# A change to a kernel

A Trainium2 kernel in raw Bass. Each change is traced through the code before it is run; then its result is given, and at the end why.

## The inputs

From the reference program:

~~~python
D_MODEL = 1024
BATCH = 1
SEQ = 1024
DEPTH = 1
CHUNK = 64
Q_BLOCK = 128
SGU_CHUNK = 128
HEAD_DIM = 64
D_ATTN = D_MODEL // 2
N_ATTN_HEADS = D_ATTN // HEAD_DIM
D_SGU = D_MODEL // 2
SGU_GROUP_DIM = 64
N_SGU_GROUPS = D_SGU // SGU_GROUP_DIM
D_MIX = D_ATTN + D_SGU
D_IN = 3 * D_ATTN + N_ATTN_HEADS + 2 * D_SGU
D_FF = -(-8 * D_MODEL // (3 * 256)) * 256
EPS = 1e-6
CTX_LEN = 256
GRID_W = 64
N_HEADS = 16
N_KV_HEADS = 4
GROUP = N_HEADS // N_KV_HEADS
HEAD_DIM_2 = D_MODEL // N_HEADS
ATTN_WIDTH = N_HEADS * HEAD_DIM_2
KV_WIDTH = N_KV_HEADS * HEAD_DIM_2
WINDOW = 128
ROPE_BASE = 10000.0
CONV_WIDTH = D_MODEL
CONV_SIZE = 3
N_EXPERTS = 16
EXPERT_FF = D_MODEL
CAPACITY_FACTOR = 2
N_MOD = 6
IN_WIDTH = ATTN_WIDTH + 2 * KV_WIDTH + 3 * CONV_WIDTH + 2 * D_MODEL
NEG_INF = -1e30
_drawn_inputs = setup_inputs
def setup_inputs(seed=0):
    out = dict(first_inputs(seed))
    for name, value in second_inputs(seed + 1).items():
        if name != "x":
            out[name + "_2"] = value
    return out
def setup_inputs(seed=0):
    import zlib
    import numpy as np
    out = dict(_drawn_inputs(seed))
    spreads = {}
    factors = {'sgu_ln_g': 4.874,
     'sgu_ln_b': 8.0,
     'ctx_2': 20.699,
     'b_mod_2': 3.038,
     'norm1_g_2': 7.39,
     'attn_sink_2': 8.0,
     'norm2_g_2': 51.621,
     'final_norm_g_2': 7.518,
     'c_ctx_2': 5.181,
     'w_proj_attn_2': 3.121}
    for name, (base, spread) in spreads.items():
        noise = np.random.default_rng([zlib.crc32(name.encode()), seed]).standard_normal(out[name].shape)
        drawn = base * np.exp(spread * noise) if base else spread * noise
        out[name] = jnp.asarray(drawn.astype(out[name].dtype))
    for name, factor in factors.items():
        out[name] = (out[name] * factor).astype(out[name].dtype)
    return out
~~~

## The kernel

This version passes the check below. Parts that the changes do not touch are left out, as marked.

~~~python
from contextlib import ExitStack
import numpy as np
import concourse.bass as bass
from concourse import mybir
F32 = mybir.dt.float32
F32R = mybir.dt.float32r
U32 = mybir.dt.uint32
ALU = mybir.AluOpType
ACT = mybir.ActivationFunctionType
AX = mybir.AxisListType
KB = 256
EPS = 1e-6
NEG = -1.0e30
NT = 8
# ... lines 15 to 49 left out
class Marks:
    def __init__(self, new_sem):
        self.new_sem, self.sems, self.count, self.value = new_sem, {}, {}, {}
    def sem(self, name):
        name = SEM_OF.get(name, name)
        if name not in self.sems:
            self.sems[name] = self.new_sem("s_" + name.strip("~"))
# ... lines 57 to 62 left out
    def then_inc(self, sem, by):
        return self
class Engine:
    def __init__(self, name, e, marks):
        self.name, self.e, self.marks, self.seen = name, e, marks, {}
        self.turn, self.freed, self.kept = 0, [None] * 8, ()
    def did(self, name, *key):
        return self._counted(name, key, 1)
    def landed(self, name, *key):
        return self._counted(name, key, 16)
    def named(self, name, *key):
        self.marks.value[(name, *key)] = self.marks.counted(name)
# ... lines 75 to 79 left out
    def wait_ge(self, name, *key):
        m = self.marks
        if self.e is None:
            return
        value = m.value[(name, *key)] if key or name[-1] != "~" else m.counted(name)
        sem = m.sem(name)
        if self.seen.get(sem.name, 0) < value:
            self.e.wait_ge(sem, value)
            self.seen[sem.name] = value
# ... lines 89 to 95 left out
    def take(self, b, *freed_by):
        if self.freed[b]:
            self.wait_ge(*self.freed[b])
        self.freed[b] = freed_by
    def matmul(self, o, l, r, first, last, **k):
        return Unsent() if self.e is None else self.e.matmul(o, l, r, start=first, stop=last, **k)
    def transpose(self, o, i, ident):
        return Unsent() if self.e is None else self.e.transpose(o, i, ident)
    def activation(self, o, i, fn, **k):
        return Unsent() if self.e is None else self.e.activation(o, i, fn, **k)
    def tensor_tensor(self, o, a, b, op):
        return Unsent() if self.e is None else self.e.tensor_tensor(o, a, b, op)
# ... lines 108 to 110 left out
        return Unsent() if self.e is None else self.e.scalar_tensor_tensor(out=o, in0=a, scalar=s, in1=b, op0=op0, op1=op1)
    def tensor_tensor_reduce(self, **k):
        return Unsent() if self.e is None else self.e.tensor_tensor_reduce(**k)
# ... lines 114 to 131 left out
    def max(self, o, i):
        return Unsent() if self.e is None else self.e.max(o, i)
# ... lines 134 to 140 left out
        return Unsent() if self.e is None else self.e.dma_start(o, i, accum_op=ALU.add)
# ... lines 142 to 151 left out
def wrows(w, c0, n, k0=0, nk=8):
    return w[k0 * 128:(k0 + nk) * 128, c0:c0 + n].rearrange("(k p) n -> p k n", p=128)
def tile128(i):
    return slice(i * 128, (i + 1) * 128)
# ... lines 156 to 163 left out
):
    ctx = ExitStack()
    with ctx:
        def sb(name, shape, dt=F32):
# ... lines 168 to 170 left out
        x1_dram, x2_dram, xh_dram, xa_dram, y_dram, sa_dram, sc_dram = (
            nc.dram_tensor(f"{n}_scratch", [1024, 1024], F32, kind="Internal").ap()
# ... lines 173 to 188 left out
        ident = sb("ident", [128, 128])[:]
# ... lines 190 to 192 left out
        PS = ctx.enter_context(nc.psum_tensor("PS", [128, 8, 512], F32))
# ... lines 194 to 200 left out
        def ar(kb, *dims):
            return shaped(piece(AR0 + kb, int(np.prod(dims)), F32), dims)
# ... lines 203 to 212 left out
        def feat(w, c0, n=256, gain=None):
            WT.append(([(whole, wrows(w, c0, n))], 8, n, gain))
        def rows4(w, c0, k0, nk=4, gain=None):
# ... lines 216 to 226 left out
        for c0 in (128, 256, 384):
# ... lines 228 to 230 left out
        for c0 in (2056, 1544):
# ... lines 232 to 234 left out
        for c0 in (0, 512):
# ... lines 236 to 278 left out
        def w_split(n):
            _, nk, cols_, _ = WT[n]
            kb = 16 + 16 * (n % 2) if n < W_O2 + 2 else AR0 + 88 + 16 * (n - W_O2 - 2)
            s, lo = piece(kb, 4096, F32R), 2048 if nk * cols_ > 1024 else 1024
# ... lines 283 to 289 left out
        def w_high(act, n, k0=0, k1=8):
# ... lines 291 to 297 left out
            elif n >= 2:
                act.wait_ge(*w_done.get(n - 2, ("w_low", 0)))
# ... lines 300 to 306 left out
        def w_low(dve, n, k0=0, k1=8):
# ... lines 308 to 324 left out
        bank_of = {}
        def feat_group(pe, n, mt, h, rhs, sem, key, freed_by, ready=None):
            H, L = w_split(n)
            b = pe.bank(*freed_by)
            bank_of[(sem, *key)] = b
# ... lines 330 to 338 left out
        def tok_group(pe, n, i, k0, nk, K, lhs, sem, key, freed_by, wk0=0):
# ... lines 340 to 347 left out
        def ps(sem, *key):
            return PS[:, bank_of.get((sem, *key), 0), :]
        def turn4(pe, src, k0, m, sem, key, freed_by):
            b = pe.bank(*freed_by)
            bank_of[(sem, *key)] = b
# ... lines 353 to 399 left out
        def setup_pool(pool):
            pool.memset(ident, 0.0).then_inc(*pool.did("pool_order~"))
            pool.wait_ge("pool_order~")
            pool.affine_select(out=ident, in_=ident, compare_op=ALU.not_equal, fill=1.0, base=0,
                               pattern=[[-1, 128]], channel_multiplier=1).then_inc(*pool.did("masks", "ident"))
# ... lines 405 to 498 left out
        def setup_pe(pe):
            pe.wait_ge("masks", "ident")
# ... lines 501 to 504 left out
            pe.transpose(PS[:, 7, 128:136], bs[0:8, :], ident[0:8, 0:8]).then_inc(*pe.did("vec_turned"))
# ... lines 506 to 615 left out
        nms, rsum = sm(2, 16), sm(2, 16)
# ... lines 617 to 627 left out
        def scores(b):
            return PS[:, b:b + 2, :].rearrange("p a n -> p (a n)")
# ... lines 630 to 635 left out
        def qk1(pe, s):
# ... lines 637 to 643 left out
            for c0 in range(0, n, 512):
                wd = min(512, n - c0)
                for a in range(2):
                    hp = slice(64 * a, 64 * a + 64)
                    t = pe.matmul(PS[:, score_banks1(s, a)[c0 // 512], 0:wd], q[hp, tile128(i)], k[hp, c0:c0 + wd], True, True,
                                  skip_group_check=True)
# ... lines 650 to 1136 left out
        def mod_add(dve, q):
            c = q // 4
            dve.wait_ge(f"mod_raw{q % 2}", q)
            for k in range(2):
                for j in mod_rows(c):
                    s_ = cc[:, j, 2 * (q % 4) + k:2 * (q % 4) + k + 1]
                    if q % 4 + k == 0:
# ... lines 1144 to 1146 left out
                        dve.tensor_scalar(acc_of(c, j), mraw[q % 2][:, k, :], s_, None, ALU.mult).then_inc(*dve.did("mod_step", c, j))
                    else:
                        dve.wait_ge("mod_step", c, j)
                        dve.scalar_tensor_tensor(acc_of(c, j), mraw[q % 2][:, k, :], s_, acc_of(c, j), ALU.mult, ALU.add).then_inc(
# ... lines 1151 to 1241 left out
        def gu_high(act, c, P):
# ... lines 1243 to 1246 left out
            if P in ("P6", "P7", "P5", "P3"):
                act.wait_ge("gu_sum", c, {"P6": "S2", "P7": "S3", "P5": "S1", "P3": "S4"}[P])
            if m < 8:
                act.wait_ge(*w_done.get(W_O + 2 + m // 4, ("w_low", 0)))
# ... lines 1251 to 1261 left out
        def gu_sums(pool, c):
# ... lines 1263 to 1267 left out
            for S, P, a, b, op in (("S1", "P5", a21, a22, ALU.add), ("S2", "P6", S_of["S1"], a11, ALU.subtract),
# ... lines 1269 to 1273 left out
                if S == "S4":
                    pool.wait_ge("gu_sum", c, "S2")
# ... lines 1276 to 1357 left out
        hs = [tuple(rr(32 + 4 * j + a, 512) for a in (0, 2)) for j in range(4)]
# ... lines 1359 to 1391 left out
        def h_ring_load(sp, j):
# ... lines 1393 to 1397 left out
            sp.dma_start(h_slot[s_], h_block(b, t, 1)).then_inc(*sp.landed(f"h_in{s_}", "d", j))
        def w_ring_load(sp, j):
# ... lines 1400 to 1405 left out
            sp.dma_start(w_slot[s_], w_block(b, t, 1)).then_inc(*sp.landed(f"wd_in{s_}", "d", j))
# ... lines 1407 to 1410 left out
        ASIDE = [("S1", 0), ("S1", 1), ("S1", 2), ("S3", 0), ("S2", 0), ("S2", 1), ("S2", 2), ("T3", 0),
                 ("S3", 1), ("T3", 1), ("S3", 2), ("T3", 2)]
        SUM_AT = {("T1", 0): 4, ("T1", 1): 5, ("T1", 2): 11, ("S1", 0): 13, ("S1", 1): 17, ("S1", 2): 21, ("S3", 0): 25,
                  ("S2", 0): 28, ("S2", 1): 31, ("S2", 2): 34, ("T3", 0): 38, ("S3", 1): 42, ("T3", 1): 43,
                  ("S3", 2): 46, ("T3", 2): 47}
        places_aside = [dU3, shaped(piece(8, 2048, F32), (4, 512))]
        def aside_load(sp, S, c):
# ... lines 1418 to 1422 left out
            src = w_block("B12", t0, m) if S == "T3" else h_block({"S1": "A22", "S2": "A11", "S3": "A21"}[S], t0, m)
# ... lines 1424 to 1453 left out
        def down_sp(sp):
            sp.wait_ge("gu_acc", 21, "P7")
            for c, (t0, m) in enumerate(CHUNKS):
# ... lines 1457 to 1492 left out
        def ffn_pe(pe):
            gu_product(pe, 0, "P1")
            gu_product(pe, 1, "P1")
            pe.kept = early = (bank_of["gu_acc", 1, "P1"],)
# ... lines 1497 to 1501 left out
            pe.kept += (bank_of["gu_acc", 0, "P5"],)
# ... lines 1503 to 1505 left out
            pe.kept += (bank_of["gu_acc", 0, "P7"],)
# ... lines 1507 to 1521 left out
        def down_pe(pe):
            for P in DN_ORDER:
                added = P in ("P2", "P3")
                for t in range(11):
                    n = dn_step(P, t)
                    (ah, al), (bh, bl) = hs[n % 4], ws[n % 4]
                    pe.wait_ge("h_low", n, "B")
                    for i in range(4):
                        b = dn_bank(P, i)
                        if t == 0:
                            pe.take(b, *(("dn_s1", i) if P == "P1" else ("x2_half", DN_TAKEN[P], i)))
                        mm3(pe, PS[:, b, :], (ah[:, tile128(i)], al[:, tile128(i)]), (bh, bl), t == 0 and not added, t == 10,
                            **(dict(skip_group_check=True) if added else {})).then_inc(*pe.did("dn_acc", n, i))
                    if P == "P3" and 2 <= t < 6:
                        _, a, k0 = md_parts[t - 2]
                        pe.wait_ge("cx_shifted", a)
                        pe.turn = t - 2
                        turn4(pe, cx[:, a, :], k0, 4, "md_turned", ("c", a, k0), ("md_low", md_no["c", a, k0]))
            pe.turn = 0
# ... lines 1541 to 1574 left out
        def dn_source(n, x):
            P, t = DN_ORDER[n // 11], n % 11
            if x == "A":
                if P in ("P5", "P6", "P3"):
                    return s_all[:, t, :], added({"P5": "S1", "P6": "S2", "P3": "S4"}[P], t)
# ... lines 1580 to 1591 left out
        def dn_highs(act, n):
            for x, ring in (("A", hs), ("B", ws)):
# ... lines 1594 to 1603 left out
        def dn_lows(dve, n):
            for x, ring in (("A", hs), ("B", ws)):
# ... lines 1606 to 1616 left out
        def dn_sum(dve, S, c):
# ... lines 1618 to 1621 left out
            if S == "T1":
                v, ready = ring_rows(W_AT, "P1", w_ring, "wd_in", c)
                out_, a, b, op = tv, v, tv, ALU.subtract
                ready.append((CT_IN[c],))
            elif S == "S1":
                out_, a, b, op, ready = sv, sv, aside, ALU.add, []
            elif S == "S2":
# ... lines 1629 to 1741 left out
        def h2_mean(dve, h):
            s4 = slice(4 * h, 4 * h + 4)
# ... lines 1744 to 1845 left out
        def ffn_pool(pool):
# ... lines 1847 to 1861 left out
            for i in range(4, NT):
# ... lines 1863 to 1878 left out
        def down_pool(pool):
# ... lines 1880 to 1905 left out
            for i in range(4, NT):
# ... lines 1907 to 1910 left out
        kc, vc, v2, k2 = ar(128, 2, 256), ar(130, 2, 256), ar(132, 8, 256), ar(144, 2, 1024)
        cosT, sinT = ar(68, 1024), ar(72, 1024)
        SB = {"S1": ar(64, 4, 128), "S2": ar(66, 4, 128), "S3": ar(124, 4, 128), "S4": ar(126, 4, 128)}
# ... lines 1914 to 1920 left out
        md_no = {(*t, k0): 2 * n + k0 // 4 for n, t in enumerate(md_tiles) for k0 in (0, 4)}
# ... lines 1922 to 2004 left out
        def kc_pe(pe, mt):
            H, L = w_split(W_K2)
            b = pe.bank("kc_out_v" if mt else "kc_out_a")
            bank_of["kc_acc", mt] = b
# ... lines 2009 to 2014 left out
        def v2_pe(pe, n):
            H, L = w_split(W_V2)
            b = pe.bank(*v2_out(n))
            bank_of["v2_acc", n] = b
# ... lines 2019 to 2041 left out
        ST_SUM = {"P6": "S2", "P7": "S3", "P5": "S1", "P3": "S4"}
# ... lines 2043 to 2065 left out
        def st_sums(e, c):
            if c == NST or e.name != ("DVE" if c else "POOL"):
# ... lines 2068 to 2073 left out
            for S, P, a, b, op in (("S1", "P5", a21, a22, ALU.add), ("S2", "P6", SB["S1"], a11, ALU.subtract),
                                   ("S3", "P7", a11, a21, ALU.subtract), ("S4", "P3", a12, SB["S2"], ALU.subtract)):
                if c:
                    e.wait_ge("w_low", W_ST + c - 1, P)
                if S == "S2":
                    e.wait_ge(st_sum(c), c, "S1")
                if S == "S4":
                    e.wait_ge(st_sum(c), c, "S2")
                e.tensor_tensor(SB[S], a, b, op).then_inc(*e.did(st_sum(c), c, S))
        def st_high(act, c, P):
# ... lines 2084 to 2090 left out
            else:
                act.wait_ge(*w_done.get(W_K2 if ST_PLACE[P] >= 32 else W_V2, ("w_low", 0)))
# ... lines 2093 to 2107 left out
        def st_product(pe, c, P):
            H, L = st_split(P)
            Bh, Bl = XB[ST_B[P]]
            if P == "P2":
                bank_of["st_acc", c, P] = bank_of["st_acc", c, "P1"]
                pe.wait_ge("st_s1", c)
            elif P == "P3":
                bank_of["st_acc", c, P] = bank_of["st_acc", c, "P5"]
                pe.wait_ge("st_up", c, "22")
            else:
                bank_of["st_acc", c, P] = pe.bank(*{"P1": ("st_c11", c), "P6": ("st_up", c, "U2"), "P7": ("st_up", c, "U3"),
# ... lines 2119 to 2121 left out
            for k in range(4):
                t = mm3(pe, ps("st_acc", c, P), (H[:, k, :], L[:, k, :]), (Bh[:, k, :], Bl[:, k, :]),
                        k == 0 and P not in ("P2", "P3"), k == 3, **(dict(skip_group_check=True) if P in ("P2", "P3") else {}))
# ... lines 2125 to 2228 left out
        def conv_taps(dve, m, step):
            y = yb[m % 2]
            w0, w1, w2_ = (vecT[:, V_CW + 8 * s_ + m:V_CW + 8 * s_ + m + 1] for s_ in range(3))
# ... lines 2232 to 2279 left out
        def second_sp(sp):
            w_load(sp, W_ST)
            w_load(sp, W_ST + 1)
            for i in range(NT):
# ... lines 2284 to 2293 left out
            sp.dma_start(k2, q_dram[1024:1280, :].rearrange("(k p) n -> p k n", p=128)).then_inc(*sp.landed("k_in"))
# ... lines 2295 to 2305 left out
            for i in range(4, NT):
                q_load(sp, i)
        def second_pe(pe):
# ... lines 2309 to 2330 left out
            pe.kept = (bank_of["st_acc", 0, "P1"], bank_of["st_acc", 0, "P5"])
# ... lines 2332 to 2335 left out
            pe.kept = (bank_of["st_acc", 0, "P5"], bank_of["st_acc", 0, "P7"])
# ... lines 2337 to 2345 left out
            pe.turn = 0
        def second_act(act):
# ... lines 2348 to 2351 left out
            act.activation(kc[:, 0, :], ps("kc_acc", 0)[:, 0:256], ACT.Copy).then_inc(*act.did("kc_out_a"))
# ... lines 2353 to 2394 left out
            for c in range(1, NST):
# ... lines 2396 to 2410 left out
                if c == LAST:
                    for k in range(4):
                        y_high(act, 0, k)
# ... lines 2414 to 2417 left out
        def second_dve(dve):
# ... lines 2419 to 2430 left out
            dve.tensor_copy(kc[:, 1, :], ps("kc_acc", 1)[:, 0:256]).then_inc(*dve.did("kc_out_v"))
# ... lines 2432 to 2476 left out
            for c in range(1, NST):
# ... lines 2478 to 2512 left out
                if c == LAST:
                    y_low(dve, 0, 0)
                    y_low(dve, 0, 1)
                st_c12(dve, c)
        def second_pool(pool):
            pool.dma_start(sinkr, attn_sink_2[0].rearrange("a b -> (a b)").partition_broadcast(128)).then_inc(*pool.landed("sink_in"))
# ... lines 2519 to 2530 left out
            for c in range(NST):
# ... lines 2532 to 2542 left out
                if kind == "g":
                    gate_store(pool, j, *((0, 0) if c == 0 else (1, 1)))
                    gate_store(pool, j, *((1, 1) if c == 0 else (0, 0)))
                    if c == LAST:
                        mix_masks(pool)
                    gate_store(pool, j, 1, 0)
# ... lines 2549 to 2555 stand in the diff
        q2t = ar(0, 8, 8, 128)
        yl_raw = [ar(76, 8, 512), ar(92, 8, 512)]
        yl_of = [rr(76, 8, 512), rr(92, 8, 512)]
        yh_at = [64, 66, 124, 126, 108, 110, 112, 114, 116, 118, 120, 122, 68, 70, 72, 74]
        yh = [rr(kb, 512) for kb in yh_at]
        gs = [ar(57, 512), ar(59, 512)]
        pcb = [ar(140, 512), ar(142, 512)]
        NS2 = 64
        NFILL = 64
        def q2_of(i):
            return q2t[:, (i + 4) % 8]
        def q_load(sp, i):
            sp.dma_start(q2_of(i), q_dram[0:1024, tile128(i)].rearrange("(k p) n -> p k n", p=128)).then_inc(*sp.landed(f"q_in{i}"))
# ... lines 2569 to 2574 left out
        def y_high(act, h, k):
            act.wait_ge(f"y_back{h}")
            n = 8 * h + k
            if n < 4:
                act.wait_ge("w_low", W_ST + LAST)
            elif n < 12:
                act.wait_ge("st_acc", LAST, "P3")
            else:
                for x in range(4):
                    act.wait_ge(f"g_st{x}", 7)
            act.activation(yh_of(h, k), yl_raw[h][:, k, :], ACT.Copy).then_inc(*act.did("y_high", h, k))
        def y_low_of(h):
            return "y_low_p" if h else "y_low"
        def y_low(e, h, k):
            e.wait_ge("y_high", h, k)
            e.tensor_tensor(yl_of[h][:, k, :], yl_raw[h][:, k, :], yh_of(h, k).bitcast(F32), ALU.subtract).then_inc(
                *e.did(y_low_of(h), h, k))
        def y_parts(s):
            return [(n // 8, n % 8) for n in (2 * s + 4, 2 * s + 5)] if s < 6 else []
        def step2(s):
            i, pr, j = s // 8, s // 4 % 2, s % 4
            return i, pr, j, (8 * pr + j, 8 * pr + 4 + j)
        def keys2(i):
            return ["c0", "c1"] + list(range(max(0, i - 1), min(NT, i + 2)))
# ... lines 2599 to 2607 stand in the diff
            if n >= 2:
                sp.wait_ge("pc_out", n - 2)
            else:
                sp.wait_ge("st_acc", LAST, "P2")
                for x in range(4):
                    sp.wait_ge(f"g_st{x}", 7)
            sp.dma_start(gs[n % 2], sc_dram[tile128(n // 2), half512(n % 2)]).then_inc(*sp.landed(f"gl{n % 2}", "c", n))
        def mix_sp(sp):
            gs_load(sp, 0)
            gs_load(sp, 1)
            for j in range(8):
                gs_load(sp, 2 * j + 2)
# ... lines 2620 to 2651 stand in the diff
                for c in chunks2(s):
                    pe.wait_ge(*p2_out(s, c))
            pe.take(7, "o2_taken", g)
            ks = keys2(i)
            for n, j in enumerate(ks):
                for a in range(2):
                    vs = slice((2 * pr + a) * 64, (2 * pr + a + 1) * 64)
                    val = vc[:, int(j[1]), vs] if isinstance(j, str) else v2[:, j, vs]
                    rows = PT2[a][:, n, :] if n < 4 else PT5[:, a, :]
# ... lines 2661 to 2668 stand in the diff
            for j in range(4):
                t = pe.transpose(PS[:, b, tile128(j)], rspread[:, j, :], ident)
            t.then_inc(*pe.did("o2_sums", g))
        def fill_part(pe, p, k1):
            n, k = p // 4, 2 * (p % 4) + k1
            w, h = W_PC + n // 2, n % 2
            H, L = w_split(w)
            if k == 0:
                pe.take(6, "pc_out", n)
            pe.wait_ge("w_low", w)
            pe.wait_ge(y_low_of(h), h, k)
            t = mm3(pe, PS[:, 6, :], (H[:, k, :], L[:, k, :]), (yh_of(h, k), yl_of[h][:, k, :]), k == 0, k == 7)
            if k == 7:
                t.then_inc(*pe.did("pc_acc", n))
                w_done[w] = ("pc_acc", n)
        def mix_pe(pe):
            pe.wait_ge("k_in")
            pe.wait_ge(*v2_out(4))
            pe.wait_ge(*v2_out(5))
# ... lines 2688 to 2723 stand in the diff
                e.tensor_copy(p2_place(s, c), p).then_inc(*e.did("p2_out_v", s, c))
        def exp2(act, s, a):
            if s >= NS2:
                return
# ... lines 2728 to 2734 stand in the diff
            hs = slice(8 * (g % 2), 8 * (g % 2) + 8)
            act.wait_ge("sink_arg", g)
            act.activation(esk[:, hs], esk[:, hs], ACT.Exp).then_inc(*act.did("sink_exp", g))
        def o2_take(act, g):
            act.wait_ge("o2_acc", g)
            if g >= 2:
# ... lines 2741 to 2766 stand in the diff
            o2_take(act, 15)
        def max2(dve, s):
            i, pr, j, heads = step2(s)
            n = 128 * len(keys2(i))
# ... lines 2771 to 2785 stand in the diff
            dve.reciprocal(rinv[:, hs], rinv[:, hs]).then_inc(*dve.did("o2_rinv", g))
        def o2_normed(dve, g):
            dve.wait_ge("o2_taken", g)
            dve.wait_ge("o2_sums", g)
            dve.tensor_tensor(q2_of(g // 2)[:, 4 * (g % 2):4 * (g % 2) + 4, :], on[g % 2].rearrange("p (k n) -> p k n", n=128),
                              ps("o2_sums", g).rearrange("p (k n) -> p k n", n=128), ALU.mult).then_inc(*dve.did("o2_out", g))
        def pc_take(dve, n):
            dve.wait_ge("pc_acc", n)
            dve.wait_ge(f"gl{n % 2}", "c", n)
            if n >= 2:
                dve.wait_ge(f"pc_st{n % 2}", n - 2)
            dve.tensor_tensor(pcb[n % 2], PS[:, 6, :], gs[n % 2], ALU.mult).then_inc(*dve.did("pc_out", n))
        def mix_dve(dve):
            dve.wait_ge("amask")
            dve.wait_ge("sink_in")
            dve.tensor_scalar(nsink, sinkr, -1.0, None, ALU.mult).then_inc(*dve.did("dve_order~"))
            dve.wait_ge("dve_order~")
# ... lines 2803 to 2824 stand in the diff
            pool.memset(amask0, 0.0).then_inc(*pool.did("pool_order~"))
            pool.wait_ge("pool_order~")
            pool.affine_select(out=amask[:, 256:384], in_=amask[:, 256:384], compare_op=ALU.is_ge, fill=NEG, base=0,
                               pattern=[[1, 128]], channel_multiplier=-1).then_inc(*pool.did("amask", 0))
            pool.affine_select(out=amask[:, 512:640], in_=amask[:, 512:640], compare_op=ALU.is_ge, fill=NEG, base=0,
                               pattern=[[-1, 128]], channel_multiplier=1).then_inc(*pool.did("amask", 1))
            pool.affine_select(out=amask0[:, 384:512], in_=amask0[:, 384:512], compare_op=ALU.is_ge, fill=NEG, base=0,
                               pattern=[[-1, 128]], channel_multiplier=1).then_inc(*pool.did("amask", 2))
        def mix_pool(pool):
            for s in range(NS2):
                for h, k in y_parts(s):
                    if h:
                        y_low(pool, h, k)
                if s % 4 == 3:
                    g = s // 4
                    hs = slice(8 * (g % 2), 8 * (g % 2) + 8)
# ... lines 2841 to 2843 left out
                    pool.tensor_copy(rspread.rearrange("p j (a d) -> p j a d", d=64),
                                     rinv[:, hs].rearrange("p (a j) -> p j a", j=4).unsqueeze(3).to_broadcast(
# ... lines 2846 to 2905 left out
                    *act.did("m2_high", n))
        def proj_dve(dve):
            for h in range(2):
                if h:
                    w_low(dve, W_PA + 1)
                for k in range(8):
                    if h == 0 and k == 2:
                        dve.wait_ge("o2_acc", 15)
                        dve.wait_ge("s2_acc", 63)
                    if h == 0 and k == 4:
                        o2_normed(dve, 15)
                    if h == 0 and k == 5:
                        dve.wait_ge("pc_st0")
                        dve.wait_ge("pc_st1")
                    dve.wait_ge("o2_high", h, k)
                    dve.tensor_tensor(by_tile(ol[:, k, half512(h)]), o2_raw(k, h), by_tile(oh[:, k, half512(h)]).bitcast(F32),
                                      ALU.subtract).then_inc(*dve.did("o2_low", h, k))
# ... lines 2923 to 2939 left out
        def proj_pool(pool):
# ... lines 2941 to 2946 left out
            for a, c in enumerate((4, 3)):
                pool.dma_start(a2raw[0:8, a, :], rows_dram[0, 1024 * c:1024 * c + 1024].rearrange("(k p) -> k p", p=128)).then_inc(
                    *pool.landed("grows_in"))
            for i in range(NT):
# ... lines 2951 to 2964 left out
        ROUTE = [("out", 0, 0, 0, 4), ("out", 1, 0, 0, 4), ("out", 2, 0, 0, 4), ("out", 0, 0, 4, 8), ("out", 1, 0, 4, 8),
                 ("out", 2, 0, 4, 8), ("shift",), ("out", 0, 1, 0, 8), ("norm", 0),
                 ("out", 1, 1, 0, 8), ("turn", 0, 0), ("turn", 0, 4), ("norm", 1),
                 ("out", 2, 1, 0, 8), ("route", 0, 0, 8), ("turn", 1, 0), ("turn", 1, 4), ("norm", 2), ("choose", 0),
                 ("out", 3, 0, 0, 8), ("route", 1, 0, 8), ("turn", 2, 0), ("turn", 2, 4), ("choose", 1),
                 ("out", 3, 1, 0, 8), ("route", 2, 0, 8), ("norm", 3), ("choose", 2),
                 ("out", 4, 0, 0, 8), ("turn", 3, 0), ("turn", 3, 4),
                 ("out", 4, 1, 0, 8), ("route", 3, 0, 8), ("norm", 4), ("choose", 3),
                 ("out", 5, 0, 0, 8), ("turn", 4, 0), ("turn", 4, 4),
                 ("out", 5, 1, 0, 8), ("route", 4, 0, 8), ("norm", 5), ("choose", 4),
                 ("out", 6, 0, 0, 8), ("turn", 5, 0), ("turn", 5, 4), ("pair", 0),
                 ("out", 6, 1, 0, 8), ("route", 5, 0, 8), ("norm", 6), ("choose", 5),
                 ("out", 7, 0, 0, 8), ("turn", 6, 0), ("turn", 6, 4), ("pair", 1),
                 ("out", 7, 1, 0, 4), ("route", 6, 0, 8), ("turn", 7, 0), ("choose", 6), ("out", 7, 1, 4, 8),
                 ("pair", 2), ("route", 7, 0, 4), ("turn", 7, 4), ("norm", 7), ("route", 7, 4, 8), ("choose", 7), ("pair", 3)]
# ... lines 2980 to 2995 left out
        def out2_sp(sp):
            for n in range(W_O2 + 1, W_END):
                w_load(sp, n)
            for i in range(NT):
                x2_tile_load(sp, i)
        def out2_part(pe, i, c, k0, k1):
            if k0 == 0:
                bank_of["o2p_acc", i, c] = pe.bank("x3_gated", i, c)
            for k in range(k0, k1):
# ... lines 3005 to 3009 left out
            if k1 == 8:
                t.then_inc(*pe.did("o2p_acc", i, c))
        def out2_pe(pe):
            pe.turn = 0
            b = pe.bank("a2_cols")
            bank_of["a2_turned",] = b
            pe.wait_ge("grows_in")
            for a in range(2):
                t = pe.transpose(PS[:, b, 8 * a:8 * a + 8], a2raw[0:8, a, :], ident[0:8, 0:8])
            t.then_inc(*pe.did("a2_turned"))
            for what, *part in ROUTE:
# ... lines 3021 to 3023 left out
                elif what == "shift":
                    b = pe.bank("lc_out")
                    bank_of["lc_acc",] = b
# ... lines 3027 to 3031 left out
                elif what == "turn":
# ... lines 3033 to 3035 left out
                elif what == "route":
                    k0, k1 = part
                    if k0 == 0:
                        bank_of["lg_acc", i] = pe.bank("lg_raw", i)
                    pe.wait_ge("wr_gain")
                    pe.wait_ge(*x3T_out(i, 0))
                    if k1 == 8:
                        pe.wait_ge(*x3T_out(i, 4))
                    for k in range(k0, k1):
                        t = pe.matmul(ps("lg_acc", i)[:, 0:16], x3T[i % 2][:, k, :], wr2[:, k, :], k == 0, k == 7)
                    if k1 == 8:
                        t.then_inc(*pe.did("lg_acc", i))
                elif what == "pair":
                    if i == 0:
                        b = pe.bank("top", 0)
                        bank_of["aff_turned",] = b
                        pe.kept = (b,)
                    pe.wait_ge("softmax", i + 4)
                    pe.transpose(PS[0:32, bank_of["aff_turned",], tile128(i)], aff2[:, i, :], ident).then_inc(*pe.did("aff_turned", i))
        def out2_act(act):
# ... lines 3056 to 3058 left out
            for what, *part in ROUTE:
# ... lines 3060 to 3070 left out
                elif what == "turn" and part[0] == 4:
# ... lines 3072 to 3084 left out
        def out2_dve(dve):
# ... lines 3086 to 3096 left out
            for what, *part in ROUTE:
# ... lines 3098 to 3126 left out
                elif what == "turn" and part[0] == 0:
# ... lines 3128 to 3145 left out
        def out2_pool(pool):
# ... lines 3147 to 3152 left out
            for i in range(NT):
# ... lines 3154 to 3167 left out
        for e_ in range(16):
# ... lines 3169 to 3173 left out
            for what, j in steps:
                if what in ("turn_x", "turn_h"):
                    moe_order.append((what, j, None))
                elif j >= 0:
                    moe_order.append((what, j, len(EW)))
# ... lines 3179 to 3190 left out
        def e_load(sp, n):
# ... lines 3192 to 3197 left out
            elif n == 8:
                for s_ in range(3):
                    sp.wait_ge(f"xh_st{s_}")
                sp.wait_ge("x3_turned", 7, 4)
            elif n == 10:
                sp.wait_ge("x3_scaled")
                for s_ in range(4):
                    sp.wait_ge(f"xa_st{s_}")
# ... lines 3206 to 3231 left out
        def keep_busy(pe, n):
            b = pe.bank()
            for _ in range(n):
                pe.matmul(PS[:, b, 0:128], ident, ident, True, True)
        def router_pe(pe):
# ... lines 3237 to 3239 left out
            bank_of["top_turned",] = b
            pe.wait_ge("top_idf")
            pe.transpose(PS[:, b, 0:32], vals[0:32], ident[0:32, 0:32])
            pe.transpose(PS[:, b, 32:64], idf[0:32], ident[0:32, 0:32]).then_inc(*pe.did("top_turned"))
            b = pe.bank("idx_out")
            bank_of["top_reversed",] = b
# ... lines 3246 to 3304 left out
        def expert_product(pe, n, lhs, what, e, freed_by):
            banks = [pe.bank(freed_by, e, c) for c in range(2)]
            for c in range(2):
                bank_of["e_acc", what, e, c] = banks[c]
            order = {("up", 14): UP_14, ("up", 15): UP_15, ("down", 15): DOWN_15}.get((what, e), BY_TILE)
# ... lines 3310 to 3342 left out
        def e_freed(n):
            return w_freed.get(n, ("e_acc", n))
# ... lines 3345 to 3431 left out
        def moe_dve(dve):
            turn_x_dve(dve, 0)
            for what, e, n in moe_order:
# ... lines 3435 to 3474 left out
                elif what == "down" and e < 15:
                    dve.wait_ge("grows_in")
                    for s_ in range(4):
                        dve.wait_ge(f"xa_st{s_}")
# ... lines 3479 to 3500 left out
        def moe_pool(pool):
            for s_ in range(4):
                pool.wait_ge(f"xa_st{s_}")
            for s_ in range(3):
                pool.wait_ge(f"xh_st{s_}")
# ... lines 3506 to 3526 left out
        def final_sp(sp):
# ... lines 3528 to 3532 left out
            for i in range(NT):
                sp.wait_ge("e_low", 181 + i // 2)
                sp.dma_start(XF[i], xa_dram[tile128(i), :]).then_inc(*sp.landed(f"x_in{i}", "f"))
            for i in range(NT):
# ... lines 3537 to 3674 left out
        for name, run in (("PE", run_pe), ("ACT", run_act), ("DVE", run_dve), ("POOL", run_pool), ("SP", run_sp)):
# ... lines 3676 to 3688 left out
        def _(eng):
            run_dve(Engine("DVE", eng, marks))
# ... lines 3691 to 3702 left out
    row = (n // 64).astype(np.float32)[:, None] * inv[None, :]
# ... lines 3704 to 3708 left out
def kernel(**inputs):
# ... lines 3710 to 3716 left out
    for name in _INS + ["cos", "sin"]:
        a = _np.ascontiguousarray(cos if name == "cos" else sin if name == "sin" else inputs[name])
        arrays[f"in_{name}_dram"] = a
        args.append(nc.dram_tensor(f"in_{name}_dram", a.shape, _mybir.dt.from_np(a.dtype), kind="ExternalInput").ap())
    for i, (shape, dtype) in enumerate(_OUTS):
        dt = _mybir.dt.from_np(_np.dtype(dtype))
        args.append(nc.dram_tensor(f"out_{i}_dram", shape, dt, kind="ExternalOutput").ap())
# ... lines 3724 to 3727 left out
~~~

## The check

Each version is built for the chip and then run in the instruction-level simulator with its race detector on. The run must end, and the outputs must be finite and agree with the reference within bounds. A version can fail by a data race, a semaphore race, a deadlock, NaN or inf, wrong values, a read of memory that it has not written, or a refusal by the build. The simulator fills memory that was never written with NaN and refuses most reads of bytes that still belong to an earlier tile.

## Change 1, to the kernel above

~~~diff
--- before.py
+++ after.py
@@ -2549,7 +2549,7 @@
                     gate_store(pool, j, 0, 1)
         amask, amask0, rspread = ar(48, 640), ar(50.5, 512), ar(52.5, 4, 128)
         sinkr, esk, nsink = sm(16), sm(16), sm(16)
-        S2 = [[ar(32 + 5 * i + 2.5 * a, 640) for a in range(2)] for i in range(3)]
+        S2 = [[ar(32 + 5 * i + 2.5 * a, 640) for a in range(2)] for i in range(3)] + [[ar(54.5, 640), ar(61, 640)]]
         PT2 = [piece(24 + 16 * a, 2048, F32).rearrange("p (k n) -> p k n", n=512) for a in range(2)]
         PT5 = piece(4, 1024, F32).rearrange("p (a n) -> p a n", n=512)
         on = sil
@@ -2599,9 +2599,11 @@
         def chunks2(s):
             return [0, 1] + ([2] if len(keys2(s // 8)) == 5 else [])
         def p2_out(s, c):
-            return ("p2_out_v" if c == 1 or (c == 2 and s % 2) else "p2_out_a", s, c)
+            if c == 2:
+                return ("p2_out_v" if s // 2 % 2 else "p2_out_a", s | 1, 2)
+            return ("p2_out_v" if c else "p2_out_a", s, c)
         def p2_place(s, c):
-            return PT2[c][:, :, tile128(s % 4)] if c < 2 else PT5[:, :, tile128(s % 4)]
+            return PT2[c][:, :, tile128(s % 4)] if c < 2 else PT5[:, :, 128 * (s % 4) - 128:128 * (s % 4) + 128]
         def gs_load(sp, n):
             if n >= 16:
                 return
@@ -2620,32 +2622,48 @@
                 if j < 7:
                     w_load(sp, W_PC + j + 2)
                 gs_load(sp, 2 * j + 3)
+        QK_PIECES = ((0, 1, 384, 640), (1, 0, 256, 640), (0, 0, 0, 256), (1, 1, 256, 640), (0, 0, 256, 512), (0, 0, 512, 640),
+                     (1, 0, 0, 256), (0, 1, 0, 256), (1, 1, 0, 128), (0, 1, 256, 384), (1, 1, 128, 256))
+        def scores2(s, a, lo, hi):
+            o = 640 * (2 * a + s % 2)
+            return PS[:, 0:5, :].rearrange("p b n -> p (b n)")[:, o + lo:o + hi]
         def qk2(pe, s):
             i, pr, j, heads = step2(s)
             pe.wait_ge(f"q_in{i}")
-            for a in range(2):
-                pe.take(2 * a, "s2_max", s, a)
-                pe.take(2 * a + 1, "s2_max", s, a)
-            k0, k1 = max(0, i - 1), min(NT, i + 2)
-            pieces_ = [(0, 256, kc[:, pr, :]), (256, 256, k2[:, pr, k0 * 128:(k0 + 2) * 128])]
-            if k1 - k0 == 3:
-                pieces_.append((512, 128, k2[:, pr, tile128(k1 - 1)]))
-            for c0, wd, keys in pieces_:
-                for a in range(2):
+            for b in range(5):
+                pe.take(b, "s2_max", s + 1, 1)
+            k0, n = max(0, i - 1), 128 * len(keys2(i))
+            for x, (a, b, lo, hi) in enumerate(QK_PIECES):
+                hi = min(hi, n)
+                if lo < hi:
                     hp = slice(64 * a, 64 * a + 64)
-                    t = pe.matmul(PS[:, 2 * a + c0 // 512, c0 % 512:c0 % 512 + wd], q2_of(i)[hp, 4 * pr + j, :], keys[hp, :],
-                                  True, True, skip_group_check=True)
-            t.then_inc(*pe.did("s2_acc", s))
+                    keys = kc[hp, pr, lo:hi] if hi <= 256 else k2[hp, pr, k0 * 128 + lo - 256:k0 * 128 + hi - 256]
+                    if x == 6:
+                        pe.wait_ge("s2_begun", s)
+                    t = pe.matmul(scores2(s + b, a, lo, hi), q2_of(i)[hp, 4 * pr + j + b, :], keys, True, True, skip_group_check=True)
+                    if x == 0:
+                        t.then_inc(*pe.did("s2_begun", s))
+                    if x == 6:
+                        t.then_inc(*pe.did("s2_acc", s))
+            t.then_inc(*pe.did("s2_acc", s + 1))
+        def turn_bank(pe):
+            pe.turn += 1
+            return 5 if pe.turn % 2 else 7
         def turn2(pe, s, c):
-            b = 4 + pe.turn % 2
-            pe.turn += 1
+            b = turn_bank(pe)
             pe.take(b, *p2_out(s, c))
             bank_of["p2_turned", s, c] = b
-            for n, (a, k) in enumerate([(c, k) for k in range(4)] if c < 2 else [(0, 4), (1, 4)]):
-                pe.wait_ge("s2_exp", s, a)
-                t = pe.transpose(PS[:, b, tile128(n)], S2[s % 3][a][:, tile128(k)], ident)
+            for k in range(4):
+                pe.wait_ge("s2_exp", s, c)
+                t = pe.transpose(PS[:, b, tile128(k)], S2[s % 4][c][:, tile128(k)], ident)
             t.then_inc(*pe.did("p2_turned", s, c))
-            pe.named("p2_turned", s)
+        def turn_fifth(pe, s):
+            b = turn_bank(pe)
+            pe.take(b, *p2_out(s, 2))
+            bank_of["p2_turned", s + 1, 2] = b
+            for n, (a, s_) in enumerate(((0, s), (0, s + 1), (1, s), (1, s + 1))):
+                t = pe.transpose(PS[:, b, tile128(n)], S2[s_ % 4][a][:, tile128(4)], ident)
+            t.then_inc(*pe.did("p2_turned", s + 1, 2))
         def values2(pe, g):
             i, pr = g // 2, g % 2
             for s in range(4 * g, 4 * g + 4):
@@ -2661,8 +2679,7 @@
                     t = pe.matmul(PS[64 * a:64 * a + 64, 7, :], val, rows, n == 0, n == len(ks) - 1, skip_group_check=True)
             t.then_inc(*pe.did("o2_acc", g))
         def sums2(pe, g):
-            b = 4 + pe.turn % 2
-            pe.turn += 1
+            b = turn_bank(pe)
             pe.take(b, "o2_out", g)
             bank_of["o2_sums", g] = b
             pe.wait_ge("o2_spread", g)
@@ -2688,36 +2705,38 @@
             pe.wait_ge("kc_out_a")
             pe.wait_ge("kc_out_v")
             qk2(pe, 0)
-            for s in range(NS2):
-                j = s % 4
-                if s == 0:
-                    for k1 in range(2):
-                        fill_part(pe, 0, k1)
-                if s + 1 < NS2:
-                    qk2(pe, s + 1)
-                if s and j == 0:
+            for s in range(2):
+                for k1 in range(2):
+                    fill_part(pe, s, k1)
+            for s in range(0, NS2, 2):
+                if s + 2 < NS2:
+                    qk2(pe, s + 2)
+                if s and s % 4 == 0:
                     values2(pe, s // 4 - 1)
-                turn2(pe, s, 0)
-                turn2(pe, s, 1)
-                if s:
-                    for k1 in range(2):
-                        fill_part(pe, s, k1)
+                pe.turn = 0
+                for s_ in (s, s + 1):
+                    for c in range(2):
+                        turn2(pe, s_, c)
+                        if s:
+                            fill_part(pe, s_, c)
                 if len(chunks2(s)) == 3:
-                    turn2(pe, s, 2)
-                if s > 4 and j == 1:
+                    turn_fifth(pe, s)
+                pe.named("p2_turned", s)
+                pe.named("p2_turned", s + 1)
+                if s and s % 4 == 0:
                     sums2(pe, s // 4 - 1)
             values2(pe, 15)
             sums2(pe, 15)
             pe.turn = 0
         def p2_evacuate(e, s, c):
-            if c not in chunks2(s) or p2_out(s, c)[0] != {"ACT": "p2_out_a", "DVE": "p2_out_v"}[e.name]:
+            if c not in chunks2(s) or p2_out(s, c)[1] != s or p2_out(s, c)[0] != {"ACT": "p2_out_a", "DVE": "p2_out_v"}[e.name]:
                 return
             e.wait_ge("p2_turned", s, c)
             if s == 0 and c == 1:
                 e.wait_ge("y_st0", 6)
             if s >= 4:
                 e.wait_ge("o2_acc", s // 4 - 1)
-            p = PS[:, bank_of.get(("p2_turned", s, c), 4), 0:512 if c < 2 else 256].rearrange("p (k n) -> p k n", n=128)
+            p = PS[:, bank_of.get(("p2_turned", s, c), 5), :].rearrange("p (k n) -> p k n", n=128 if c < 2 else 256)
             if e.name == "ACT":
                 e.activation(p2_place(s, c), p, ACT.Copy).then_inc(*e.did("p2_out_a", s, c))
             else:
@@ -2728,7 +2747,7 @@
             i, pr, j, heads = step2(s)
             h = heads[a]
             act.wait_ge("s2_max", s, a)
-            v = S2[s % 3][a][:, 0:128 * len(keys2(i))]
+            v = S2[s % 4][a][:, 0:128 * len(keys2(i))]
             act.activation(v, v, ACT.Exp, bias=nms[:, i % 2, h:h + 1], scale=-1.0, accum_out=rsum[:, i % 2, h:h + 1]).then_inc(
                 *act.did("s2_exp", s, a))
         def sink_exp(act, g):
@@ -2741,26 +2760,30 @@
                 act.wait_ge("o2_out", g - 2)
             act.activation(on[g % 2], PS[:, 7, :], ACT.Copy).then_inc(*act.did("o2_taken", g))
         def mix_act(act):
-            exp2(act, 0, 0)
-            exp2(act, 0, 1)
-            for s in range(NS2):
+            for s in range(2):
+                exp2(act, s, 0)
+                exp2(act, s, 1)
+            for s in range(0, NS2, 2):
                 if s >= 12 and s % 8 == 4:
                     w_high(act, W_PC + s // 8 + 1)
-                if s % 4 == 0 and s:
-                    sink_exp(act, s // 4 - 1)
-                if s == 0:
-                    exp2(act, 1, 0)
-                    exp2(act, 1, 1)
+                if s % 4 == 2:
+                    sink_exp(act, s // 4)
+                late = s and s % 4 == 0
+                if late:
+                    exp2(act, s + 2, 0)
+                    exp2(act, s + 2, 1)
+                    o2_take(act, s // 4 - 1)
                 p2_evacuate(act, s, 0)
-                if s:
-                    exp2(act, s + 1, 0)
-                    exp2(act, s + 1, 1)
-                p2_evacuate(act, s, 2)
-                if s > 4 and s % 4 == 1:
-                    o2_take(act, s // 4 - 1)
-                for h, k in y_parts(s):
-                    y_high(act, h, k)
-            sink_exp(act, 15)
+                if not late:
+                    exp2(act, s + 2, 0)
+                    exp2(act, s + 2, 1)
+                p2_evacuate(act, s + 1, 0)
+                exp2(act, s + 3, 0)
+                exp2(act, s + 3, 1)
+                p2_evacuate(act, s + 1, 2)
+                for s_ in (s, s + 1):
+                    for h, k in y_parts(s_):
+                        y_high(act, h, k)
             act.wait_ge("pc_acc", 15)
             for k in range(4):
                 o2_round(act, 0, k)
@@ -2771,15 +2794,18 @@
             for a in range(2):
                 h = heads[a]
                 dve.wait_ge("s2_acc", s)
-                if s >= 3:
-                    dve.wait_ge("p2_turned", s - 3)
-                dve.tensor_tensor_reduce(out=S2[s % 3][a][:, 0:n], in0=scores(2 * a)[:, 0:n], in1=(amask if i else amask0)[:, 0:n],
+                if s >= 4:
+                    dve.wait_ge("p2_turned", s - 4)
+                dve.tensor_tensor_reduce(out=S2[s % 4][a][:, 0:n], in0=scores2(s, a, 0, n), in1=(amask if i else amask0)[:, 0:n],
                                          scale=-0.125, scalar=nsink[:, h:h + 1], op0=ALU.add, op1=ALU.min,
                                          accum_out=nms[:, i % 2, h:h + 1]).then_inc(*dve.did("s2_max", s, a))
+        def sink_arg(dve, g):
+            i, hs = g // 2, slice(8 * (g % 2), 8 * (g % 2) + 8)
+            dve.wait_ge("s2_max", 4 * g + 3, 1)
+            dve.tensor_tensor(esk[:, hs], sinkr[:, hs], nms[:, i % 2, hs], ALU.add).then_inc(*dve.did("sink_arg", g))
         def row_sums2(dve, g):
             i, hs = g // 2, slice(8 * (g % 2), 8 * (g % 2) + 8)
             dve.wait_ge("s2_exp", 4 * g + 3, 1)
-            dve.tensor_tensor(esk[:, hs], sinkr[:, hs], nms[:, i % 2, hs], ALU.add).then_inc(*dve.did("sink_arg", g))
             dve.wait_ge("sink_exp", g)
             dve.tensor_tensor(rinv[:, hs], esk[:, hs], rsum[:, i % 2, hs], ALU.add).then_inc(*dve.did("dve_order~"))
             dve.wait_ge("dve_order~")
@@ -2803,22 +2829,31 @@
             max2(dve, 0)
             y_low(dve, 0, 2)
             y_low(dve, 0, 3)
-            for s in range(NS2):
+            max2(dve, 1)
+            for s in range(0, NS2, 2):
+                g, late = s // 4, s and s % 4 == 0
                 if s >= 12 and s % 8 == 4:
                     w_low(dve, W_PC + s // 8 + 1)
-                if s + 1 < NS2:
-                    max2(dve, s + 1)
+                if s % 4 == 2:
+                    if g:
+                        o2_normed(dve, g - 1)
+                    sink_arg(dve, g)
+                if s + 2 < NS2:
+                    max2(dve, s + 2)
+                    if late:
+                        max2(dve, s + 3)
                 p2_evacuate(dve, s, 1)
-                p2_evacuate(dve, s, 2)
-                for h, k in y_parts(s):
-                    if h == 0:
-                        y_low(dve, h, k)
-                if s % 4 == 3:
-                    row_sums2(dve, s // 4)
-                if s > 4 and s % 4 == 1:
-                    o2_normed(dve, s // 4 - 1)
-                if s % 4 == 3:
-                    pc_take(dve, s // 4)
+                if s + 2 < NS2 and not late:
+                    max2(dve, s + 3)
+                p2_evacuate(dve, s + 1, 1)
+                p2_evacuate(dve, s + 1, 2)
+                for s_ in (s, s + 1):
+                    for h, k in y_parts(s_):
+                        if h == 0:
+                            y_low(dve, h, k)
+                if s % 4 == 2:
+                    row_sums2(dve, g)
+                    pc_take(dve, g)
         def mix_masks(pool):
             pool.wait_ge("st_acc", LAST, "P2")
             pool.memset(amask, 0.0).then_inc(*pool.did("pool_order~"))
~~~

### Trace

1. The hunks in order.
- `S2` gains a fourth slot, `ar(54.5, 640)` and `ar(61, 640)`.
- `p2_out` and `p2_place`: chunk 2 is keyed on the odd step and fills 256 columns of `PT5`.
- `qk2` computes two steps from `QK_PIECES` into banks 0 to 4 through `scores2`; new mark `s2_begun`. `turn_bank` alternates banks 5 and 7; new `turn_fifth`.
- `sums2` uses `turn_bank`.
- `mix_pe`, `mix_act` and `mix_dve` step by two; `pe.turn = 0` on each trip.
- `p2_evacuate`, `exp2` and `max2` follow the new keys and `s % 4`.
- `sink_arg` is split out of `row_sums2`.

2. SBUF places. 640 fp32 are 2.5 KB. The new slots cover 54.5 to 57 and 61 to 63.5. `rspread` covers 52.5 to 54.5, `gs` 57 to 61, and `yh` starts at 64, so there is no overlap. `max2(dve, 3)` writes them first, at trip s=0. Earlier tenants of those bytes lie in lines left out.

3. Score layout. The offsets are a0b0 0, a0b1 640, a1b0 1280, a1b1 1920; the end is 2560, five banks. The flat columns and bank of each piece:
- x0 1024–1280, bank 2; x1 1536–1920, bank 3; x2 0–256, bank 0
- x3 2176–2560, bank 4; x4 256–512, bank 0; x5 512–640, bank 1
- x6 1280–1536, bank 2; x7 640–896, bank 1; x8 1920–2048, bank 3
- x9 896–1024, bank 1; x10 2048–2176, bank 4

No piece crosses a bank, and each of the four rows covers 0 to 640. With n=512, x5 drops out and x10 is still last. Every matmul is a single one with first and last set, so the cleared bits cost no data. Keys come from `kc` where `hi <= 256`, otherwise from `k2` shifted by 256, which matches `keys2`. With j even, the query index `4*pr+j+b` is step s+b.

4. Row tiles on one bank? The Trainium skill, page "PSUM — Partial Sum Buffer", states that different row tiles may not write one bank at the same time. Head a=0 (partitions 0–63) writes banks 0, 1 and 2 (x0). Head a=1 writes banks 2 (x6), 3 and 4. Only bank 2 is shared, and `pe.wait_ge("s2_begun", s)` before x6 waits for x0 to complete.

5. VectorE reading scores while TensorE writes them? `max2(s)` waits for `s2_acc` s, which is incremented at x6. It reads a0b0 (banks 0 and 1) and a1b0 (banks 2 and 3). After x6, TensorE still writes x7 (bank 1, 640–896), x8 (bank 3), x9 (bank 1) and x10 (bank 4).
- For a=0 with n=512, the read is 0–512, bank 0 only.
- With n=640 (i=1 to 6, from s=8), the a=0 read includes 512–640 in bank 1, while x7 and x9 write bank 1 on all 128 partitions.
- For a=1, the read starts at 1280 and runs to 1792 (n=512) or 1920, so it enters bank 3 from 1536. x8 writes 1920–2048 of bank 3.

The bytes are disjoint, but the bank and quadrants are the same.

6. Does any wait order that read after x8? In `mix_dve`, `max2(dve, 0)` follows the waits on `amask`, `sink_in` and `dve_order~`; inside it, the only wait is `s2_acc` 0. `s2_acc` 1, incremented at x10, is first waited on in `max2(dve, 1)`, which comes later. On the TensorE side, x7 to x10 carry no wait. The takes at the top of `qk2` wait only for marks left by the banks' earlier users, from the second pair on the previous pair's `("s2_max", s+1, 1)`. So `max2(0)`, a=1, reading bank 3 is unordered against x8 of `qk2(pe, 0)`. The same PSUM page says that a TensorE write and a VectorE read on one bank and quadrant collide even at disjoint columns, and that the guard must be by bank, not by address. The old code incremented `s2_acc` s only after its last matmul and took whole banks per head. This is a bank conflict with no ordering edge, present in every pair.

7. The middle trip, s=8, computes `qk2(10)` with n=640. `max2(10)` waits for `s2_acc` 10 and, since 10 ≥ 4, for `p2_turned` 6. The latter was named at the end of trip 6, before `qk2(10)` was issued, so it adds no order. Banks 1 and 3 are both exposed.

8. Score banks across pairs. `qk2(s+2)` takes all five banks against `s2_max` (s+1, 1), the last VectorE read of the previous pair. That edge holds.

9. Bank 7, now shared by turns and values. At trip s=4 the TensorE order is:
- `values2(0)` takes bank 7 and waits for `p2_out(3,1)`.
- turn(4,0) goes to bank 5.
- turn(4,1) goes to bank 7 and waits for `o2_taken` 0.
- turn(5,0) goes to bank 5, turn(5,1) to bank 7.
- `sums2(0)` gets turn 5, bank 5. With a fifth chunk, `turn_fifth` gets bank 5 and `sums2` gets bank 7.

ScalarE at s=4 runs `exp2(6)`, then `o2_take(0)`, which needs only `o2_acc` 0. `exp2(6)` needs `max2(6)`, which needs `qk2(6)`; that is issued before `values2(0)`. There is no cycle here.

10. `sums2(0)` waits for `o2_spread` 0, which follows `row_sums2(0)` at VectorE trip 2. The bank is freed by `o2_out` 0, from `o2_normed(0)` at the top of VectorE trip 6, ahead of the evacuations of that trip. `pc_take(g)` at trip 4g+2 waits for `pc_acc` g, raised by `fill_part(4g+3, 1)` in the same TensorE trip. The next take of bank 6 comes a trip later. At the end, `values2(15)` waits for the evacuation of (63,1), `sums2(15)` gets turn 5 on bank 5, and `o2_normed(15)` is in `proj_dve`. The chain ends.

11. The fifth chunk. At s=8, `turn_fifth` lays out (a0,8), (a0,9), (a1,8), (a1,9). Viewed with n=256, this gives [a][2×128], and `p2_place(9,2)` is columns 0–256 of `PT5`; at s=11 it is 256–512. The key `s // 2 % 2` is equal for s and s|1. The exp waits were already met by the four `turn2` calls before it.

12. Statistics. `sink_arg(g)` waits for `s2_max` (4g+3, 1). The same `nms` half is next written by `max2(4(g+4))`, later on VectorE. `S2[s % 4]` is rewritten only after `p2_turned` s−4, which now also covers `turn_fifth`. `rinv` reuse against Pool depends on lines 2841 to 2843, which are left out.

13. Weighing. The layout, values and wait chains close. The fault is the early `s2_acc` at x6, which lets `max2(s)` read bank 3 (and bank 1 when n=640) with nothing ordering it against x7 to x9. It is first met at `max2(dve, 0)` and recurs in all 32 pairs. The forecast is a PSUM bank conflict, reported as a data race. A pass remains possible only if no actual overlap is flagged.

Verdict before the run: it fails with a data race (chance of passing: 30 in 100).

### Result

The version failed with a data race.

~~~text
PsumBankConflict: PSUM bank conflict (core 0): DVE READ(PS) and the earlier PE WRITE(PS) both use PSUM bank 3, partitions 0-31, and nothing orders them: the earlier instruction is PE instruction #7682 and engine DVE is only synchronized with PE instructions through #7680.
Prior Instruction I-20584 :  PE Matmult out=[dt.float32@PS_set+1920:[[4096, 128], [1, 128]]] in=[dt.float32@m16_65_set+32768:[[512, 64], [1, 128]], dt.float32@m75_124_set+528512:[[8192, 64], [1, 128]]] start_tensor_calc=True stop_tensor_calc=True tile_size=(64, 128) tile_position=(64, 0) 
Current Instruction I-9914 : DVE TENSOR_TENSOR_REDUCE_ADD_MIN out=[dt.float32@m129_178_set:[[640, 128], [1, 512]], dt.float32@small_set+68:[[448, 128], [1, 1]]] in=[dt.float32@PS_set+1280:[[4096, 128], [1, 512]], dt.float32@m126_175_set:[[512, 128], [1, 512]], dt.float32@small_set+284:[[448, 128], [1, 1]], -0.125] isa_opcode=174 verify=True op_name=TENSOR_TENSOR_REDUCE_ADD_MIN rd1_en=True subdim=0 shape=CustomDveShape.TTSS imm2=0.0 row=2 perf_max=0 stateful=False 
~~~

## Trying a fix

Steps 5 and 6 found it: PE #7682, writing column 1920, is x8; #7680, where DVE's knowledge stops, is x6; the read from 1280 is `max2(0)`, a=1. `s2_acc` s must follow x9, the last write to banks 0–3; x10 touches only bank 4.

~~~diff
--- before.py
+++ after.py
@@ -2644,5 +2644,5 @@
                     if x == 0:
                         t.then_inc(*pe.did("s2_begun", s))
-                    if x == 6:
+                    if x == 9:
                         t.then_inc(*pe.did("s2_acc", s))
             t.then_inc(*pe.did("s2_acc", s + 1))
~~~

`max2(s)` reads banks 0 to 3, also with n=640, and x7, x8 and x9 now precede its semaphore. x9 exists for both n, so each step still gets one increment; no wait lies between x6 and x9, so no cycle is added. The s2_begun wait stays at x6. What remains open is a hidden fault: the fourth `S2` slot lies on bytes whose earlier and later tenants stand in left-out lines. A pass is likelier than not. Chance of passing: 77 in 100.

The patched version passed the check.

The run confirms that the order up to x9 is enough for the simulator; it was not run on a chip. The patch cures the fault: x7 to x9 now end before `max2(s)` may read. It gives up the overlap of those three with that read, while x10 may still overlap it. "`max2(s)` reads banks 0 to 3" holds for even s at n=640; at n=512 that read touches banks 0, 2 and 3 only. Odd s reads banks 1 to 4, after x10. The worry about the fourth `S2` slot was a guess at left-out lines; nothing was flagged there.

## Why change 1 failed

The deciding rule, from the Trainium skill, page "PSUM — Partial Sum Buffer", is that two engines on one bank and quadrant must be ordered whatever the columns. The earlier kernel had the same wait in `max2`, but `s2_acc` was raised on the last matmul of `qk2`.

A chip would be harmed too when the accesses overlap: a collision error and wrong values read (not run).

The trace in hindsight. Steps 5 and 6 decided it, and they hold: they named the exposed read and write, and the missing edge between them.

The result settles the doubt of step 13: nothing ordered the two instructions, and that was enough to be flagged. The bank 1 exposure at n = 640 of steps 5 and 7 was not reached in the failing run; the patched version does not have it.

Step 2 (earlier tenants of the new `S2` slot) and step 12 (`rinv` reuse) rested on left-out lines; the patched version keeps both, which clears them in the simulator only.

To carry over. When several results are packed into shared PSUM banks and a reader is released by an increment in the middle of a run of matmuls, list the banks the reader touches and the banks of every matmul after that increment that does not itself wait for the reader. Any common bank and quadrant needs an order between the two, by a later increment or a wait, even at disjoint columns.
